# A change to a kernel

A Trainium2 kernel in Tile. Each change is traced through the code before it is run; then its result is given, and at the end why.

## The inputs

From the reference program:

~~~python
D_MODEL = 2048
BATCH = 1
SEQ = 512
DEPTH = 1
N_MIXERS = 4
PLE_DIM = 256
EPS = 1e-6
BLOCK = 128
SWA_HEADS = 32
SWA_KV_HEADS = 4
SWA_HEAD_DIM = 64
SWA_GROUP = SWA_HEADS // SWA_KV_HEADS
SWA_WIDTH = SWA_HEADS * SWA_HEAD_DIM
SWA_KV_WIDTH = SWA_KV_HEADS * SWA_HEAD_DIM
WINDOW = 128
REL_BUCKETS = 32
REL_MAX_DIST = 128
CONV_WIDTH = D_MODEL
CONV_TAPS = 3
SSM_WIDTH = D_MODEL
SSM_GROUP = 16
SSM_STATE = 64
SSM_GROUPS = SSM_WIDTH // SSM_GROUP
DT_MIN = 1e-3
DT_MAX = 1e-1
FOX_HEADS = 32
FOX_HEAD_DIM = 64
FOX_WIDTH = FOX_HEADS * FOX_HEAD_DIM
kernel_name = 'hybrid_swa_conv_s5_fox_trunk'
~~~

The reference program's inputs, by name, type and shape:

~~~text
x: float32 [1, 512, 2048]
p: float32 [1, 1, 512, 256]
norm_g: float32 [1, 2048]
final_g: float32 [2048]
rel_bias: float32 [32, 32]
swa_w_in: float32 [1, 2048, 4608]
swa_w_out: float32 [1, 2048, 2048]
swa_sinks: float32 [1, 32]
conv_w_in: float32 [0, 2048, 8192]
conv_kernel: float32 [0, 3, 2048]
conv_w_out: float32 [0, 2048, 2048]
ssm_w_in: float32 [0, 2048, 4096]
ssm_lam_re: float32 [0, 128, 64]
ssm_lam_im: float32 [0, 128, 64]
ssm_log_dt: float32 [0, 128]
ssm_b_re: float32 [0, 128, 64, 16]
ssm_b_im: float32 [0, 128, 64, 16]
ssm_c_re: float32 [0, 128, 16, 64]
ssm_c_im: float32 [0, 128, 16, 64]
ssm_d: float32 [0, 2048]
ssm_w_glu: float32 [0, 2048, 4096]
ssm_b_glu: float32 [0, 4096]
ssm_w_out: float32 [0, 2048, 2048]
fox_w_in: float32 [0, 2048, 8192]
fox_w_fg: float32 [0, 2048, 32]
fox_b_fg: float32 [0, 32]
fox_w_out: float32 [0, 2048, 2048]
ple_proj: float32 [1, 256, 2048]
ple_norm: float32 [1, 2048]
ple_gate: float32 [1, 2048, 2048]
~~~

## The kernel

This version passes the check below. Parts that the changes do not touch are left out, as marked.

~~~python
from contextlib import ExitStack
from functools import partial as partial_of
import numpy as np
import concourse.bass as bass
import concourse.tile as tile
from concourse import mybir
from concourse.masks import make_identity
from concourse._compat import with_exitstack
F32 = mybir.dt.float32
F32R = mybir.dt.float32r
AF = mybir.ActivationFunctionType
ALU = mybir.AluOpType
AX = mybir.AxisListType
PSUM = bass.MemoryType.PSUM
D = 2048
S = 512
P = 128
KC = D // P
NB = S // P
HEADS = 32
KVH = 4
HD = 64
PAIRS = HEADS // 2
TWOS = PAIRS // 2
HB = P // 2
UNITS = S // HB
BUCKETS = 32
MAX_DIST = 128
WINDOW = 128
PLE = 256
EPS = 1e-6
MASKED = -3.0e38
TOEP = 384
WARM = 34
PAD = 32
def bucket_of(dist):
    exact = BUCKETS // 2
    d = np.maximum(dist, 1).astype(np.float32)
    large = exact + (
        np.log(d / exact) / np.log(MAX_DIST / exact) * (BUCKETS - exact)
    ).astype(np.int32)
    large = np.minimum(large, BUCKETS - 1)
    return np.where(dist < exact, dist, large).astype(np.int32)
@with_exitstack
def trunk_kernel(ctx: ExitStack, tc: tile.TileContext, a: dict):
    nc = tc.nc
    def pool(name, bufs=1, **kw):
        return ctx.enter_context(tc.tile_pool(name=name, bufs=bufs, **kw))
    ctx.enter_context(tc.manual_schedule(engines={mybir.EngineType.PE, mybir.EngineType.SP}))
    const = pool("const")
    psum = pool("psum", bufs=2, space=PSUM)
    banks_s = ExitStack()
    others = {"s": banks_s.enter_context(tc.tile_pool(name="psum_s", bufs=2, space=PSUM))}
    const.tile([P, PAD], F32, name="pad")
    pn = const.tile([P, KC], F32, name="pn")
# ... lines 56 to 59 left out
    more = mid.enter_context(tc.tile_pool(name="more", bufs=KC // 2))
    def quarter(name):
        return whole.tile([P, 4, S], F32, tag="quarter", name=name)
    def bank(name, tag):
        return others.get(tag, psum).tile([P, 512], F32, tag=tag, name=name)
    WE = 1024
    class Weights:
        def __init__(self, ahead):
            self.srcs, self.ahead, self.raw, self.made = [], ahead, [], []
        def add(self, src):
            self.srcs.append(src)
        def load(self, upto):
            for i in range(len(self.raw), upto):
                self.raw.append(wpool.tile([P, WE], F32, tag="wraw", name=f"wraw{i}"))
                nc.sync.dma_start(self.raw[i], self.srcs[i])
        def _make(self, i):
            self.load(i + 1)
            raw = self.raw[i]
            hi = wpool.tile([P, WE], F32R, tag="whi", name=f"whi{i}")
            lo = wpool.tile([P, WE], F32R, tag="wlo", name=f"wlo{i}")
            nc.scalar.copy(hi, raw)
            nc.vector.tensor_sub(lo, raw, hi.bitcast(F32))
            self.made.append(tuple(t.rearrange("p (k c) -> p k c", k=8) for t in (hi, lo)))
        def get(self, i):
            while len(self.made) <= min(i + self.ahead, len(self.srcs) - 1):
                self._make(len(self.made))
            return self.made[i]
    W = Weights(ahead=2)
    def mm3(ps, sh, sl, mh, ml, first, last, more=False):
        nc.tensor.matmul(ps, sh, mh, start=first, stop=False, skip_group_check=more)
        nc.tensor.matmul(ps, sh, ml, start=False, stop=False, skip_group_check=more)
        nc.tensor.matmul(ps, sl, mh, start=False, stop=last, skip_group_check=more)
    sinkb = const.tile([P, PAIRS], F32, name="sinkb")
    ident = const.tile([P, P], F32, name="ident")
    make_identity(nc, ident)
    kvq = mid.enter_context(tc.tile_pool(name="kvq", bufs=1))
    rb = kvq.tile([P, S], F32, name="rb")
    pre = ExitStack()
    start_pool = pre.enter_context(tc.tile_pool(name="start", bufs=3))
    w0s = {0: start_pool.tile([P, 768], F32, tag="w0", name="w0_0")}
    nc.scalar.dma_start(w0s[0][:, 512:], a["w_first"][0][:, 512:])
    warm = const.tile([P, 1], F32, name="warm")
    nc.vector.memset(warm, 1.0)
    nc.scalar.activation(warm, warm, AF.Sqrt)
    ones = nc.const_aps.tensor(1.0, [P, P], mybir.dt.bfloat16)
    warm_ps = bank("warm_ps", "p")
    for _ in range(WARM):
        nc.tensor.matmul(warm_ps[:, :P], ones, ones, start=True, stop=True)
    xh, xl = [], []
    q_ps = {t: bank(f"qps{t}", "p") for t in range(2)}
    kt_ps = [bank(f"ktps{t}", "s") for t in range(2)]
    v_ps = [bank(f"vps{t}", "ttoo"[t]) for t in range(NB)]
    rstd1 = const.tile([P, NB], F32, name="rstd1")
    sclq = const.tile([P, UNITS], F32, name="sclq")
    ssq1 = const.tile([P, NB], F32, name="ssq1")
    def run(gen):
        for _ in gen:
            pass
    def rsqrt_mean(out, ssq, n, nm):
        w = out.shape[-1]
        ms = const.tile([P, w], F32, name=f"ms_{nm}")
        rt = const.tile([P, w], F32, name=f"rt_{nm}")
        y = const.tile([P, w], F32, name=f"y_{nm}")
        t = const.tile([P, w], F32, name=f"t_{nm}")
        nc.vector.tensor_scalar(ms, ssq, 1.0 / n, EPS, op0=ALU.mult, op1=ALU.add)
        nc.scalar.activation(rt, ms, AF.Sqrt)
        yield
        nc.vector.reciprocal(y, rt)
        nc.vector.tensor_mul(t, y, y)
        nc.vector.tensor_mul(t, t, ms)
        nc.vector.tensor_scalar(t, t, -0.5, 1.5, op0=ALU.mult, op1=ALU.add)
        nc.vector.tensor_mul(out, y, t)
    q_at = {int(0.5 + 3.516 * (c // 2)) - 2 + c % 2: c for c in range(2, PAIRS)}
    kinds, g = [], 0
    for m in range(2 * PAIRS - 2):
        if m in q_at:
            kinds.append(("q", q_at[m]))
        else:
            kinds.append(("g", g))
            g += 1
    for kind, c in kinds:
        for n in range(2):
            W.add(a["w_gate_in" if kind == "g" else "w_q"][c][:, n * WE : (n + 1) * WE])
    for k in range(KC):
        both = start_pool.tile([P, 2, 768], F32R, tag="w0s", name=f"w0s{k}")
        wh, wl = both[:, 0], both[:, 1]
        xg = start_pool.tile([P, S + 1], F32, tag="xr", name=f"xr{k}")
        nc.sync.dma_start(xg, a["xT"][k * P : (k + 1) * P, :])
        xr, g1 = xg[:, :S], xg[:, S:]
        w0 = w0s[0] if k == 0 else start_pool.tile([P, 768], F32, tag="w0", name=f"w0_{k}")
        cuts = [slice(512, 768), slice(0, 512)] if k == 0 else [slice(0, 768)]
        for c in cuts[-1:]:
            nc.sync.dma_start(w0[:, c], a["w_first"][k][:, c])
        room = acts if k < KC // 2 else more
        h = room.tile([P, S], F32R, tag="ah", name=f"xh{k}")
        l = room.tile([P, S], F32R, tag="al", name=f"xl{k}")
# ... lines 156 to 159 left out
        nc.vector.scalar_tensor_tensor(
            out=l, in0=xr, scalar=g1, in1=h.bitcast(F32), op0=ALU.mult, op1=ALU.subtract
        )
        for c in cuts[-1:]:
            nc.scalar.copy(wh[:, c], w0[:, c])
            nc.vector.tensor_sub(wl[:, c], w0[:, c], wh[:, c].bitcast(F32))
        xh.append(h)
        xl.append(l)
        f, e = k == 0, k == KC - 1
        qc = [slice(512 + t * P, 512 + (t + 1) * P) for t in range(2)]
        if f:
            for n, (sw, mx) in enumerate(((wh, h), (wl, h), (wh, l))):
                for t in range(2):
                    nc.tensor.matmul(q_ps[t], sw[:, qc[t]], mx, start=n == 0, stop=False)
        else:
            for t in range(2):
                mm3(q_ps[t], wh[:, qc[t]], wl[:, qc[t]], h, l, f, e)
        for t in range(2):
            c = slice(t * P, (t + 1) * P)
            mm3(kt_ps[t], wh[:, c], wl[:, c], h, l, f, e)
        for t in range(NB):
            c = slice(t * P, (t + 1) * P)
            for part in "hl" if f else "lh":
                if part == "h":
                    nc.tensor.matmul(v_ps[t], h[:, c], both[:, :, 256:512], start=f, stop=e, skip_group_check=True)
                else:
                    nc.tensor.matmul(
                        v_ps[t][:, :256], l[:, c], wh[:, 256:512], start=False, stop=False, skip_group_check=True
                    )
        if 3 <= k < 3 + NB:
            t = k - 3
            xn = quarter(f"xn{t}").rearrange("p k t -> p (k t)")
            nc.sync.dma_start(xn, a["x"][t * P : (t + 1) * P, :])
            nc.scalar.activation(xn, xn, AF.Square, accum_out=ssq1[:, t : t + 1])
        if k == 9:
            run(rsqrt_mean(rstd1, ssq1, D, "r1"))
            for e in range(2):
                for b in range(2):
                    nc.vector.tensor_scalar_mul(
                        sclq[HB * e : HB * e + HB].rearrange("p (n b) -> p n b", b=2)[:, :, b],
                        rstd1[HB * b : HB * b + HB], HD ** -0.5,
                    )
            rdram = tc.dram_tile([NB, P], F32, name="rdram")
            nc.gpsimd.dma_start(rdram.rearrange("t p -> p t"), rstd1)
            nc.gpsimd.dma_start(rb, rdram.rearrange("t p -> (t p)").partition_broadcast(P))
        if k == 10:
            for e in range(2):
                nc.sync.dma_start(sinkb[HB * e : HB * e + HB], a["sinks"][e].partition_broadcast(HB))
            nc.sync.dma_start(pn, a["ple_norm"])
    W.load(3)
    Q = {}
    def evac_q(c, ps):
        q = Q[c] = kvq.tile([P, UNITS, 2, HB], F32R, tag="q", name=f"q{c}", bufs=4)
        halves = slice(0, 64), slice(64, 128)
        for e in range(2):
            src = ps[halves[e]].rearrange("p (g q) -> p g q", q=HB)
            hi, lo = q[halves[e], :, e], q[halves[1 - e], :, e]
            nc.scalar.copy(hi, src)
            nc.vector.tensor_sub(lo, src, hi.bitcast(F32))
    for c in range(2):
        evac_q(c, q_ps[c])
    kt = [kvq.tile([P, S], F32, name=f"kt{t}") for t in range(2)]
    K = {}
    def make_key(h):
        t, e = divmod(h, 2)
        k = K[h] = kvq.tile([P, 2, S], F32R, tag="k", name=f"k{h}", bufs=2)
        same = slice(64 * e, 64 * e + 64)
        for o in (slice(0, 64), slice(64, 128)):
            nc.scalar.copy(k[o, 0], kt[t][same])
        for o in (slice(0, 64), slice(64, 128)):
            nc.vector.tensor_sub(k[o, 1], kt[t][same], k[same, 0].bitcast(F32))
    heads = lambda v: v.rearrange("p (h d) -> p h d", h=KVH)
    V = [kvq.tile([P, KVH, 2, HD], F32R, name=f"V{t}") for t in range(NB)]
    def split(dst, v):
        nc.scalar.copy(dst[:, :, 0, :], heads(v))
        nc.vector.tensor_sub(dst[:, :, 1, :], heads(v), dst[:, :, 0, :].bitcast(F32))
    nc.vector.tensor_mul(kt[0], kt_ps[0], rb)
    make_key(0)
    nc.vector.tensor_mul(kt[1], kt_ps[1], rb)
    full = quarter("values").rearrange("p k (t c) -> p (k t) c", t=2)
    values = [full[:, t] for t in range(NB)]
    for t in range(NB):
        nc.vector.tensor_scalar_mul(values[t], v_ps[t][:, :256], rstd1[:, t : t + 1])
        nc.vector.scalar_tensor_tensor(
            out=values[t], in0=v_ps[t][:, 256:], scalar=rstd1[:, t : t + 1], in1=values[t], op0=ALU.mult, op1=ALU.add
        )
    split(V[0], values[0])
    misc = quarter("misc")
    relb, tvec = misc[:HEADS, 1, :BUCKETS], misc[:HEADS, 2, :TOEP]
    nc.gpsimd.dma_start(relb, a["rel"])
    nc.gpsimd.memset(tvec, MASKED)
    exact = BUCKETS // 2
    bk = bucket_of(np.arange(WINDOW))
    nc.gpsimd.tensor_copy(tvec[:, P - 1 : P - 1 + exact], relb[:, :exact])
    for b in range(exact, BUCKETS):
        d = np.nonzero(bk == b)[0]
        if len(d):
            lo, n = P - 1 + int(d.min()), len(d)
            nc.gpsimd.tensor_copy(tvec[:, lo : lo + n], relb[:, b : b + 1].to_broadcast([HEADS, n]))
    tdram = tc.dram_tile([HEADS, TOEP], F32, name="tdram")
    nc.gpsimd.dma_start(tdram, tvec)
    pre.close()
    banks_s.close()
    spsum = mid.enter_context(tc.tile_pool(name="psum_w", bufs=1, space=PSUM))
    apool = mid.enter_context(tc.tile_pool(name="attn", bufs=1, reuse_waits="tile"))
    U, T, PT, O, gates, biases = {}, {}, {}, {}, {}, {}
    DV = apool.tile([P, NB - 1, 2, KVH * 2 * HD], F32R, name="DV")
    diffs = {}
    def make_diff(n):
        if n == 1:
            diffs["all"] = quarter("diffs").rearrange("p k t -> p (k t)")
        w = KVH * HD
        v = values[0] if n == 3 else diffs["all"][:, 3 * S + (n - 1) * w : 3 * S + n * w]
        lower, upper = slice(0, HB), slice(HB, P)
        nc.gpsimd.tensor_sub(v[lower], values[n][lower], values[n - 1][lower])
        nc.gpsimd.tensor_sub(v[upper], values[n - 1][upper], values[n][upper])
        dst = diffs["all"][:, (n - 1) * S : n * S].bitcast(F32R)
        split(dst.rearrange("p (h l d) -> p h l d", h=KVH, l=2), v)
    def spread_diff(n):
        src = diffs["all"][:, (n - 1) * S : n * S]
        for b in range(2):
            for o in range(2):
                nc.sync.dma_start(DV[HB * o : HB * o + HB, n - 1, b].bitcast(F32), src[HB * b : HB * b + HB])
    def first_chores(i):
        if i == 0:
            for n in range(1, NB):
                make_diff(n)
        if 1 <= i < NB:
            split(V[i], values[i])
            spread_diff(i)
    def load_bias(d):
        biases[d] = apool.tile([P, 2, P + HB], F32, tag="bias", name=f"bias{d}", bufs=2)
        for e in range(2):
            src = bass.AP(
                tensor=tdram.tensor, offset=tdram.offset + (4 * d + e) * TOEP + HB,
                ap=[[1, HB], [2 * TOEP, 2], [1, P + HB]],
            )
            nc.sync.dma_start(biases[d][HB * e : HB * e + HB], src)
    def scores(i):
        d, g = divmod(i, UNITS)
        odd = g % 2
        if g == 4 and d + 1 < TWOS:
            load_bias(d + 1)
        key = K[d // 2]
        first = max(g - 2, 0) * HB
        n = P if g < 2 else P + HB
        s_ps = spsum.tile([P, 2, S], F32, tag="w", name=f"s{i}")
        for u in range(2):
            st = Q[2 * d + u][:, g].rearrange("p e q -> p (e q)")
            nc.tensor.matmul(s_ps[:, u, : 2 * n], st, key[:, :, first : first + n], start=True, stop=True)
        t = apool.tile([P, 2, 4 + P + HB], F32, tag="t", name=f"t{i}", bufs=4)
        seen = t[:, :, 65:194] if odd else t[:, :, 0:129]
        pr = t[:, :, 65:193] if odd else t[:, :, 1:129]
        sink = 193 if odd else 0
        nc.gpsimd.tensor_copy(t[:, :, sink], sinkb[:, 2 * d : 2 * d + 2])
        bias = biases[d][:, :, ::-1]
        def add(out, in0, in1):
            nc.vector.scalar_tensor_tensor(
                out=out, in0=in0, scalar=sclq[:, g : g + 1], in1=in1, op0=ALU.mult, op1=ALU.add
            )
        if g < 2:
            if g == 0:
                nc.gpsimd.memset(t[:, :, 65:129], MASKED)
            n = HB * (g + 1)
            out = pr[:, :, :n]
            add(out, s_ps[:, :, :n], bias[:, :, 192 - n :])
            add(out, s_ps[:, :, P : P + n], out)
        else:
            add(t[:, :, 1:193], s_ps[:, :, :n], bias)
            add(t[:, :, 1:193], s_ps[:, :, n : 2 * n], t[:, :, 1:193])
            ends = t[:, :, 1:65], t[:, :, 129:193]
            nc.vector.tensor_max(ends[odd], ends[0], ends[1])
        sm = apool.tile([P, 24], F32, tag="sm", name=f"sm{i}", bufs=4)
        nc.vector.tensor_reduce(sm[:, 0:2], seen, axis=AX.X, op=ALU.max, negate=True)
        for u in range(2):
            su = seen[:, u, :]
            nc.scalar.activation(su, su, AF.Exp, bias=sm[:, u : u + 1], accum_out=sm[:, 2 + u : 3 + u])
        nc.vector.reciprocal(sm[:, 4:6], sm[:, 2:4])
        for u in range(2):
            nc.scalar.mul(pr[:, u], pr[:, u], sm[:, 4 + u : 5 + u])
        T[i] = pr
    def turn(i):
        d, g = divmod(i, UNITS)
        pr = T.pop(i)
        pt = bank(f"pt{i}", "t")[:, :256]
        for u in range(2):
            nc.tensor.transpose(pt[:, u * P : (u + 1) * P], pr[:, u, :], ident)
        r = apool.tile([P, 2, 256], F32R, tag="r", name=f"r{i}", bufs=2)
        nc.scalar.copy(r[:, 0], pt)
        nc.vector.tensor_sub(r[:, 1], pt, r[:, 0].bitcast(F32))
        own = None
        if g >= 2:
            own = apool.tile([P, 2, 256], F32R, tag="own", name=f"own{i}", bufs=2)
            rows = slice(0, P) if g % 2 else slice(0, HB)
            flat = lambda v: v[rows].rearrange("p l (u q) -> p (l u) q", q=HB)
            sign = -1 if g % 2 else 1
            nc.gpsimd.affine_select(
                out=flat(own), in_=flat(r).bitcast(F32), pattern=[[0, 8], [sign, HB]], compare_op=ALU.is_ge, fill=0.0,
                base=-HB - 1 if g % 2 else 0, channel_multiplier=-sign,
            )
            here, there = slice(HB, P), slice(0, HB)
            if g % 2 == 0:
                here, there = there, here
            nc.scalar.copy(own[there, 0], own[here, 1].bitcast(F32))
        PT[i] = (r, own)
    def weigh(i):
        d, g = divmod(i, UNITS)
        n, b = divmod(g, 2)
        kv = d // 2
        r, own = PT.pop(i)
        if g == 0:
            U[d] = apool.tile([P, 2, S], F32, tag="u", name=f"u{d}", bufs=3)
        if b == 0:
            O[d] = bank(f"o{i}", "o").rearrange("p (b u e q) -> p b u e q", b=2, u=2, e=2)
        ops = O[d]
        out = ops[:, b].rearrange("p u e q -> p (u e q)")
        first = V[0 if n == 0 else n - 1 + b][:, kv]
        for low in range(2):
            nc.tensor.matmul(out, first, r[:, low], start=low == 0, stop=own is None and low == 1)
        if own is not None:
            nc.tensor.matmul(
                out, DV[:, n - 1, b, kv * 2 * HD : (kv + 1) * 2 * HD], own[:, 0], start=False, stop=True
            )
        if b:
            tmp = apool.tile([P, 2, 2, HB], F32, tag="tmp", name=f"tmp{i}", bufs=1)
            dst = U[d][:, :, n * P : (n + 1) * P].rearrange("p u (b q) -> p b u q", b=2)
            for e, (o, x) in enumerate(((slice(0, 64), slice(64, 128)), (slice(64, 128), slice(0, 64)))):
                nc.scalar.copy(tmp[o], ops[x, :, :, e, :])
                nc.vector.tensor_add(dst[o], ops[o, :, :, e, :], tmp[o])
        if g == UNITS - 1:
            for c in (2 * d, 2 * d + 1):
                weighed.add(c)
                if c in open_gates:
                    due.append(c)
    weighed, open_gates, due = set(), set(), []
    ah, al = {}, {}
    def gate_value():
        c = due.pop(0)
        src = gates[c // 4][:, c % 4, :]
        nc.vector.tensor_mul(src, src, U[c // 2][:, c % 2])
    def silu(g, some):
        part = gates[g][:, some]
        nc.scalar.activation(part, part, AF.Silu)
        for c in range(4 * g + some.start, 4 * g + some.stop):
            open_gates.add(c)
            if c in weighed:
                due.append(c)
    def blk(t):
        return slice(t * P, (t + 1) * P)
    rooms = []
    ORDER_OUT, ORDER_PLE = (1, 7, 2, 6, 5, 3, 4), (2, 7, 1, 6, 5, 3, 4)
    summed, copies, adds = {}, [], []
    def block(nm, r, c, jj, m):
        return a[nm][2 * (c - 1) + jj, 4 * (r - 1) + m]
    SUMS = [("w_out", 7), ("w_out", 5), ("w_out", 6), ("ple_gate", 7), ("ple_gate", 5)]
    for nm, p in SUMS:
        for jj in range(2):
            for m in range(4):
                t = summed[nm, p, jj, m] = tc.dram_tile([P, WE], F32, name=f"{nm}_{p}_{jj}_{m}")
                first = {7: (1, 2), 5: (1, 1)}.get(p)
                copies.append((t, block(nm, *first, jj, m) if first else summed[nm, 7, jj, m]))
                adds.append((t, block(nm, *{7: (2, 2), 5: (1, 2), 6: (1, 1)}[p], jj, m)))
    SUM_STEPS = 2 * len(copies) + 6
    def sum_weights(i):
        if i % 2 == 0 and i // 2 < len(copies):
            nc.sync.dma_start(*copies[i // 2])
        elif i % 2 == 1 and 0 <= i // 2 - 3 < len(adds):
            nc.gpsimd.dma_start(*adds[i // 2 - 3], accum_op=ALU.add, max_dma_last_dim=8192)
    class Pieces:
        def __init__(self):
            self.specs, self.base, self.made, self.grown, self.due = [], {}, {}, {}, []
        def add(self, kind, srcs, key=None):
            self.specs.append((kind, srcs, key))
        def _prepare(self, i):
            kind, src, key = self.specs[i]
            if kind == "grow":
                t = self.grown[key]
                nc.gpsimd.dma_start(t, src, accum_op=ALU.add)
            else:
                if kind == "seed":
                    t = self.grown[key] = rooms[0].tile([P, WE], F32, tag="grown", name=f"grown{i}", bufs=8)
                else:
                    t = wpool.tile([P, WE], F32, tag="wraw", name=f"braw{i}")
                nc.sync.dma_start(t.rearrange("p (k c) -> p k c", k=2) if kind == "proj" else t, src)
            self.base[i] = t
        def _split(self, i):
            raw = self.base.pop(i)
            hi = wpool.tile([P, WE], F32R, tag="whi", name=f"bhi{i}")
            lo = wpool.tile([P, WE], F32R, tag="wlo", name=f"blo{i}")
            nc.scalar.copy(hi, raw)
            nc.vector.tensor_sub(lo, raw, hi.bitcast(F32))
            self.made[i] = tuple([t[:, :512], t[:, 512:]] for t in (hi, lo))
        def split_last(self, k, hi, lo):
            i = len(self.specs) - 8 + k
            raw = self.base.pop(i)
            nc.scalar.copy(hi, raw)
            nc.vector.tensor_sub(lo, raw, hi.bitcast(F32))
            self.made[i] = tuple([t[:, :512], t[:, 512:]] for t in (hi, lo))
        done = 0
        def ahead(self, i):
            last = len(self.specs) - 9
            for n in range(max(i, 0), min(i + 6, last) + 1):
                kind = self.specs[n][0]
                if n not in self.base and n >= self.done and kind != "grow" and (kind == "seed" or n <= i + 3):
                    self._prepare(n)
            while self.done <= min(i + 2, last):
                self._split(self.done)
                self.done += 1
        def get(self, i):
            self.ahead(i)
            key = self.specs[i][2]
            if key is not None:
                n = next((n for n in range(i + 1, len(self.specs)) if self.specs[n][2] == key), None)
                if n is not None:
                    self.due.append((i + 6, n))
            while self.due and self.due[0][0] <= i:
                self._prepare(self.due.pop(0)[1])
            return self.made.pop(i)
    B = Pieces()
    def add_stage(nm, order):
        at = {}
        def add_embeds(p, jj):
            if nm == "ple_gate" and p in (1, 5, 3, 4):
                j = jj + 2 * (p in (5, 3))
                B.add("proj", a["ple_proj"].rearrange("(k p) d -> p k d", p=P)[:, :, j * 512 : (j + 1) * 512])
# ... lines 485 to 504 left out
    class Forms:
        def __init__(self, quarters, nm):
            self.q, self.nm, self.made = quarters, nm, {}
        def steps(self, p):
            self.made[p] = []
            for h in range(2):
# ... lines 511 to 525 left out
                for n in range(2):
                    v = src[:, 2 * n : 2 * n + 2]
                    fh = acts.tile([P, 2, 256], F32R, tag="ah", name=f"fh{self.nm}{p}_{h}{n}")
                    fl = acts.tile([P, 2, 256], F32R, tag="al", name=f"fl{self.nm}{p}_{h}{n}")
# ... lines 530 to 541 left out
    def projections():
        for m, (kind, c) in enumerate(kinds):
            ps = bank(f"{kind}ps{c}", "p")
            for k in range(KC):
                if m == len(kinds) - 1 and k % 8 == 0:
                    B.ahead(k // 8 - 2)
                if m == len(kinds) - 1 and 2 <= k:
                    next(first_form, None)
                wh, wl = W.get(2 * m + k // 8)
                mm3(ps, wh[:, k % 8, :], wl[:, k % 8, :], xh[k], xl[k], k == 0, k == KC - 1)
                if k == KC - 1:
                    if kind == "q":
                        evac_q(c, ps)
                    else:
                        g = c // 4
                        if c % 4 == 0:
                            gates[g] = quarter(f"gate{g}")
                        nc.vector.tensor_mul(gates[g][:, c % 4, :], ps, rb)
                        if g == 3 and c % 4 >= 2:
                            silu(g, slice(0, 3) if c % 4 == 2 else slice(3, 4))
                        elif c % 4 == 3:
                            silu(g, slice(0, 4))
                yield
    proj = projections()
    during = ExitStack()
    during.enter_context(
        tc.manual_schedule(engines={getattr(mybir.EngineType, v) for v in ("PE", "SP", "Pool")})
    )
    load_bias(0)
    for _ in range(KC):
        next(proj)
    blocks = TWOS * UNITS
    left = KC * (len(kinds) - 1)
    for i in range(blocks + 3):
        if 2 <= i < blocks + 2:
            turn(i - 2)
        if 3 <= i:
            weigh(i - 3)
        if i < blocks:
            scores(i)
            first_chores(i)
            if i in (6, 20, 36):
                make_key(1 + i // 16)
        todo = left // (blocks + 2 - i) if i < blocks + 2 else 0
        left -= todo
        for n in range(todo):
            if n == 5 and due:
                gate_value()
            next(proj)
        if i < blocks:
            for n in range(i * SUM_STEPS // blocks, (i + 1) * SUM_STEPS // blocks):
                sum_weights(n)
    for _ in proj:
# ... lines 595 to 598 left out
    mid.close()
    others["s"] = pool("psum_s2", space=PSUM, bufs=2, reuse_waits="tile")
    late = pool("late", reuse_waits="tile")
    rooms.append(late)
    x1 = [late.tile([P, NB, 512], F32, name=f"x1_{j}") for j in range(4)]
    fg = late.tile([P, D], F32, name="fg")
    pTh = late.tile([P, 2, S], F32R, name="pTh")
    pTl = late.tile([P, 2, S], F32R, name="pTl")
    ssq2 = const.tile([P, NB, 4], F32, name="ssq2")
    ssq3 = const.tile([P, NB, 5], F32, name="ssq3")
    chain = {}
    def banks(p, jj, nm):
        if p in (6, 5, 3):
            return chain[jj]
        tag = ("to" if p in (7, 2) else "sp")[jj]
        ps = [bank(f"{nm}{p}_{jj}_{tb}", tag) for tb in range(2)]
        if p == 1:
            chain[jj] = ps
        return ps
    later = []
    def some_later(parts):
        for _ in range(-(-len(later) // parts)):
            later.pop(0)()
    def unit(p, jj, at, forms, todo):
        ps = banks(p, jj, forms.nm)
        f = forms.made[p]
        first = p not in (6, 5, 3)
# ... lines 626 to 635 left out
    def load_x(j):
        nc.sync.dma_start(x1[j], a["x"].rearrange("(t p) d -> p t d", p=P)[:, :, j * 512 : (j + 1) * 512])
    def partial(nm):
        return late.tile([P, 2, 2, 512], F32, tag="partial", name=nm, bufs=2)
    def squares(t, j):
        junk = late.tile([P, 512], F32, tag="junk", name=f"junk{j}_{t}", bufs=3)
        nc.scalar.activation(junk, x1[j][:, t, :], AF.Square, accum_out=ssq2[:, t, j : j + 1])
    hT = {}
    def turn(kp, th, tag):
        g = kp // 2
        if g not in hT:
            hT[g] = quarter(f"hT{g}")
        tp = bank(f"tp{kp}_{th}", tag)
        for n in range(2):
            k = 2 * kp + n
            for tb in range(2):
                src = x1[k // 4][:, 2 * th + tb, (k % 4) * P : (k % 4 + 1) * P]
                nc.tensor.transpose(tp[:, (2 * n + tb) * P : (2 * n + tb + 1) * P], src, ident)
        for n in range(2):
            k = 2 * kp + n
            nc.scalar.mul(hT[g][:, k % 4, th * 256 : th * 256 + 256], tp[:, n * 256 : n * 256 + 256], pn[:, k : k + 1])
# ... lines 657 to 664 left out
        for (j, t), sign in whither:
# ... lines 666 to 681 left out
            def todo():
                part = x_at.get((p, jj, next(calls)))
                if part is not None:
                    load_x(part)
                next(nxt, None)
                if p == 4:
                    for tag in "to":
                        if turns:
                            turn(*turns.pop(0), tag)
                    if jj:
                        next(ple_first, None)
# ... lines 693 to 705 left out
    rstd2 = const.tile([P, NB], F32, name="rstd2")
    ss2 = const.tile([P, NB], F32, name="ss2")
    pT = wpool.tile([P, WE], F32, tag="wraw", name="pT").rearrange("p (k t) -> p k t", k=2)
# ... lines 709 to 711 left out
    done = {t: 0 for t in range(NB)}
    def embed(t, w, tag, c=slice(0, 512)):
        e_ps = bank(f"e{t}_{done[t]}", tag)
        for k in range(2):
            mm3(e_ps[:, c], pTh[:, k, blk(t)], pTl[:, k, blk(t)], w[0][k][:, c], w[1][k][:, c], k == 0, k == 1)
        return e_ps
    def gated(t, j, zin, z, e_ps, c=slice(0, 512)):
        n = done[t]
        done[t] += 1
# ... lines 721 to 732 left out
    def gain(j):
        return fg[:, j * 512 : (j + 1) * 512]
    def by_gain(t, j):
        nc.vector.tensor_mul(x1[j][:, t, :], x1[j][:, t, :], gain(j))
    def store(t, j, queue=nc.sync):
        queue.dma_start(a["out"][t * P : (t + 1) * P, j * 512 : (j + 1) * 512], x1[j][:, t, :])
    def row(t, j, yn):
        xt = x1[j][:, t, :]
        nc.vector.scalar_tensor_tensor(out=xt, in0=xt, scalar=yn, in1=gain(j), op0=ALU.mult, op1=ALU.mult)
    s2, s7 = partial("s2"), partial("s7")
    turns = [(kp, 1) for kp in range(4)]
    def gate(p, jj, ps, e):
        zs = []
        for tb in range(2):
# ... lines 747 to 759 left out
            else:
                zs.append((tb, 2 + jj, ps[tb], late.tile([P, 512], F32, tag="junk", name=f"z{jj}_{tb}", bufs=3)))
        return [gated(*z, e[z[0]]) for z in zs]
    def gate_later(*v):
        later[:0] = [partial_of(run, z) for z in gate(*v)]
    spare = late.tile([P, 2 * WE], F32R, name="spare")
    rooms4 = {}
    early = {(5, 0, 3): 0, (5, 1, 2): 1, (5, 1, 3): 2, (3, 0, 1): 3, (3, 0, 3): 4, (3, 1, 0): 5, (3, 1, 2): 6}
    def split_last(k):
        if k == 0:
            B.split_last(k, spare[:, :WE], spare[:, WE:])
            return
        if k % 2:
            rooms4[(k - 1) // 2] = quarter(f"last{k}").rearrange("p k t -> p (k t)").bitcast(F32R)
        lo = late.tile([P, WE], F32R, tag="grown", name=f"low{k}", bufs=8)
        B.split_last(k, rooms4[(k - 1) // 2][:, (k - 1) % 2 * WE : ((k - 1) % 2 + 1) * WE], lo)
# ... lines 776 to 809 left out
    f = ple_forms.made[4]
    def block(jj, tb, tag, e_tag, c=slice(0, 512)):
        ps = bank(f"last{jj}_{tb}_{c.start}", tag)
        for k in range(8):
            fh, fl = f[k // 2]
            bh, bl = B.made[at_ple[4, jj] + k // 2]
            mm3(ps[:, c], fh[:, k % 2, blk(tb)], fl[:, k % 2, blk(tb)], bh[k % 2][:, c], bl[k % 2][:, c], k == 0, k == 7)
        e_ps = embed(2 + tb, w[jj], e_tag, c)
        z = s2[:, jj, tb, c]
        def opened():
            nc.vector.tensor_sub(z, ps[:, c], z)
            return gated(2 + tb, jj, z, z, e_ps, c)
        return opened
# ... lines 823 to 830 left out
    yn2 = const.tile([P, 3], F32, name="yn2")
    ssum = const.tile([P, 3], F32, name="ssum")
# ... lines 833 to 868 left out
    base, ms, rt, im, ys, nw, yn = (const.tile([P, 1], F32, name=f"{v}_3") for v in ("base", "ms", "rt", "im", "ys", "nw", "yn"))
# ... lines 870 to 883 left out
    by = late.tile([P, 512], F32, tag="junk", name="by", bufs=3)[:, :256]
# ... lines 885 to 893 left out
    def scaled(out, x):
        nc.vector.tensor_scalar(out, x, ys, nw, op0=ALU.mult, op1=ALU.mult)
# ... lines 896 to 906 left out
def laid_out(i):
    f = lambda v: np.ascontiguousarray(v)
    w = np.asarray(i["swa_w_in"])[0]
    tiles = lambda v: f(v.reshape(KC, P, -1, P).transpose(2, 1, 0, 3).reshape(-1, P, KC * P))
    quads = lambda v: f(
        np.asarray(v).reshape(8, 2, P, 4, 512).transpose(3, 0, 2, 1, 4).reshape(4, 8, P, 1024)
    )
    qw = HEADS * HD
    kvw = KVH * HD
    x = np.asarray(i["x"])[0]
    cols = lambda v: f(np.asarray(v).reshape(KC, P).T)
    return {
        "x": f(x),
        "xT": f(np.concatenate([x.T, np.asarray(i["norm_g"][0])[:, None]], axis=1)),
        "w_first": f(
            np.concatenate([w[:, qw : qw + 2 * kvw], w[:, : 2 * P]], axis=1).reshape(KC, P, 768)
        ),
        "w_q": tiles(w[:, :qw]),
        "w_gate_in": tiles(w[:, qw + 2 * kvw :]),
        "w_out": quads(np.asarray(i["swa_w_out"])[0]),
        "ple_gate": quads(np.asarray(i["ple_gate"])[0]),
        "ple_norm": cols(i["ple_norm"][0]),
        "final_g": f(i["final_g"]),
        "rel": f(np.asarray(i["rel_bias"]).T),
        "sinks": f(np.asarray(i["swa_sinks"])[0].reshape(PAIRS, 2).T),
        "pT": f(np.asarray(i["p"])[0, 0].T.reshape(2, P, S).transpose(1, 0, 2)),
        "ple_proj": f(np.asarray(i["ple_proj"])[0]),
    }
def kernel(**inputs):
    import concourse.bacc as _bacc
    from concourse.bass_utils import run_bass_kernel_spmd as _run
    nc = _bacc.Bacc("TRN2", target_bir_lowering=False, num_devices=1, dynamic_dma_scratch_size=8192)
    arrays, aps = {}, {}
    for name, v in laid_out(inputs).items():
        arrays[f"in_{name}"] = v
        aps[name] = nc.dram_tensor(f"in_{name}", v.shape, mybir.dt.from_np(v.dtype), kind="ExternalInput").ap()
    aps["out"] = nc.dram_tensor("out_0", (S, D), F32, kind="ExternalOutput").ap()
    with tile.TileContext(nc) as tc, tc.manual_schedule(engines={mybir.EngineType.PE}):
        trunk_kernel(tc, aps)
    r = _run(nc, [arrays], core_ids=[0])
    return r.results[0]["out_0"].reshape(1, S, D)
~~~

## The check

Each version is built for the chip and then run in the instruction-level simulator with its race detector on. The run must end, and the outputs must be finite and agree with the reference within bounds. A version can fail by a data race, a semaphore race, a deadlock, NaN or inf, wrong values, a read of memory that it has not written, or a refusal by the build. The simulator fills memory that was never written with NaN and refuses most reads of bytes that still belong to an earlier tile. Tile gives a tile its slot at its first write; tiles of one tag take their slots in the order in which the code first writes them, while other ready work may be reordered; a deadlock over slots is found when the kernel is built.

## Change 1, to the kernel above

~~~diff
--- before.py
+++ after.py
@@ -21,9 +21,11 @@
 KVH = 4
 HD = 64
 PAIRS = HEADS // 2
-TWOS = PAIRS // 2
+GROUP = HEADS // KVH
 HB = P // 2
-UNITS = S // HB
+QB = P // GROUP
+STEP = 2 * QB
+STEPS = S // STEP
 BUCKETS = 32
 MAX_DIST = 128
 WINDOW = 128
@@ -89,7 +91,7 @@
         nc.tensor.matmul(ps, sh, mh, start=first, stop=False, skip_group_check=more)
         nc.tensor.matmul(ps, sh, ml, start=False, stop=False, skip_group_check=more)
         nc.tensor.matmul(ps, sl, mh, start=False, stop=last, skip_group_check=more)
-    sinkb = const.tile([P, PAIRS], F32, name="sinkb")
+    sinkb = const.tile([P, KVH], F32, name="sinkb")
     ident = const.tile([P, P], F32, name="ident")
     make_identity(nc, ident)
     kvq = mid.enter_context(tc.tile_pool(name="kvq", bufs=1))
@@ -110,7 +112,6 @@
     kt_ps = [bank(f"ktps{t}", "s") for t in range(2)]
     v_ps = [bank(f"vps{t}", "ttoo"[t]) for t in range(NB)]
     rstd1 = const.tile([P, NB], F32, name="rstd1")
-    sclq = const.tile([P, UNITS], F32, name="sclq")
     ssq1 = const.tile([P, NB], F32, name="ssq1")
     def run(gen):
         for _ in gen:
@@ -129,14 +130,10 @@
         nc.vector.tensor_mul(t, t, ms)
         nc.vector.tensor_scalar(t, t, -0.5, 1.5, op0=ALU.mult, op1=ALU.add)
         nc.vector.tensor_mul(out, y, t)
-    q_at = {int(0.5 + 3.516 * (c // 2)) - 2 + c % 2: c for c in range(2, PAIRS)}
-    kinds, g = [], 0
-    for m in range(2 * PAIRS - 2):
-        if m in q_at:
-            kinds.append(("q", q_at[m]))
-        else:
-            kinds.append(("g", g))
-            g += 1
+    kinds, upto = [], {"q": 2, "g": 0}
+    for kind in "qq" + "gqqqqgg" * (KVH - 1) + "ggggggg":
+        kinds.append((kind, upto[kind]))
+        upto[kind] += 1
     for kind, c in kinds:
         for n in range(2):
             W.add(a["w_gate_in" if kind == "g" else "w_q"][c][:, n * WE : (n + 1) * WE])
@@ -193,33 +190,41 @@
             nc.scalar.activation(xn, xn, AF.Square, accum_out=ssq1[:, t : t + 1])
         if k == 9:
             run(rsqrt_mean(rstd1, ssq1, D, "r1"))
-            for e in range(2):
-                for b in range(2):
-                    nc.vector.tensor_scalar_mul(
-                        sclq[HB * e : HB * e + HB].rearrange("p (n b) -> p n b", b=2)[:, :, b],
-                        rstd1[HB * b : HB * b + HB], HD ** -0.5,
-                    )
             rdram = tc.dram_tile([NB, P], F32, name="rdram")
             nc.gpsimd.dma_start(rdram.rearrange("t p -> p t"), rstd1)
             nc.gpsimd.dma_start(rb, rdram.rearrange("t p -> (t p)").partition_broadcast(P))
         if k == 10:
-            for e in range(2):
-                nc.sync.dma_start(sinkb[HB * e : HB * e + HB], a["sinks"][e].partition_broadcast(HB))
+            for h in range(GROUP):
+                nc.sync.dma_start(sinkb[QB * h : QB * h + QB], a["sinks"][h].partition_broadcast(QB))
             nc.sync.dma_start(pn, a["ple_norm"])
     W.load(3)
-    Q = {}
+    Q, raw_q = {}, {}
     def evac_q(c, ps):
-        q = Q[c] = kvq.tile([P, UNITS, 2, HB], F32R, tag="q", name=f"q{c}", bufs=4)
+        kv, u = divmod(c, 4)
+        for n in range(2):
+            if u == 0:
+                raw_q[kv, n] = kvq.tile([P, 4, S // 2], F32, tag="rawq", name=f"rawq{kv}_{n}", bufs=3)
+            here = slice(n * (S // 2), (n + 1) * (S // 2))
+            nc.vector.tensor_mul(raw_q[kv, n][:, u], ps[:, here], rb[:, here])
+    def make_q(n):
+        kv, b = divmod(n, NB)
+        q = Q[n] = kvq.tile([P, P // QB, GROUP, QB], F32R, tag="q", name=f"q{n}", bufs=2)
         halves = slice(0, 64), slice(64, 128)
+        src = raw_q[kv, b // 2][:, :, b % 2 * P : b % 2 * P + P].rearrange("p u (g q) -> p g u q", q=QB)
+        at = q.rearrange("p g (u e) q -> p g u e q", e=2)
         for e in range(2):
-            src = ps[halves[e]].rearrange("p (g q) -> p g q", q=HB)
-            hi, lo = q[halves[e], :, e], q[halves[1 - e], :, e]
-            nc.scalar.copy(hi, src)
-            nc.vector.tensor_sub(lo, src, hi.bitcast(F32))
+            nc.scalar.copy(at[halves[e], :, :, e], src[halves[e]])
+        for e in range(2):
+            hi = at[halves[e], :, :, e].bitcast(F32)
+            nc.vector.tensor_sub(at[halves[1 - e], :, :, e], src[halves[e]], hi)
     for c in range(2):
         evac_q(c, q_ps[c])
     kt = [kvq.tile([P, S], F32, name=f"kt{t}") for t in range(2)]
     K = {}
+    def scaled_key(t):
+        nc.vector.scalar_tensor_tensor(
+            out=kt[t], in0=kt_ps[t], scalar=HD ** -0.5, in1=rb, op0=ALU.mult, op1=ALU.mult
+        )
     def make_key(h):
         t, e = divmod(h, 2)
         k = K[h] = kvq.tile([P, 2, S], F32R, tag="k", name=f"k{h}", bufs=2)
@@ -233,9 +238,9 @@
     def split(dst, v):
         nc.scalar.copy(dst[:, :, 0, :], heads(v))
         nc.vector.tensor_sub(dst[:, :, 1, :], heads(v), dst[:, :, 0, :].bitcast(F32))
-    nc.vector.tensor_mul(kt[0], kt_ps[0], rb)
+    scaled_key(0)
     make_key(0)
-    nc.vector.tensor_mul(kt[1], kt_ps[1], rb)
+    scaled_key(1)
     full = quarter("values").rearrange("p k (t c) -> p (k t) c", t=2)
     values = [full[:, t] for t in range(NB)]
     for t in range(NB):
@@ -287,47 +292,58 @@
         if 1 <= i < NB:
             split(V[i], values[i])
             spread_diff(i)
-    def load_bias(d):
-        biases[d] = apool.tile([P, 2, P + HB], F32, tag="bias", name=f"bias{d}", bufs=2)
-        for e in range(2):
+    def load_bias(kv):
+        biases[kv] = apool.tile([P, P + HB], F32, tag="bias", name=f"bias{kv}", bufs=2)
+        for h in range(GROUP):
             src = bass.AP(
-                tensor=tdram.tensor, offset=tdram.offset + (4 * d + e) * TOEP + HB,
-                ap=[[1, HB], [2 * TOEP, 2], [1, P + HB]],
+                tensor=tdram.tensor, offset=tdram.offset + (GROUP * kv + h) * TOEP + HB, ap=[[1, QB], [1, P + HB]]
             )
-            nc.sync.dma_start(biases[d][HB * e : HB * e + HB], src)
+            nc.sync.dma_start(biases[kv][QB * h : QB * h + QB], src)
+    def where(i):
+        kv, j = divmod(i, STEPS)
+        g, half = divmod(j, 2)
+        return kv, j, g, 2 * half
     def scores(i):
-        d, g = divmod(i, UNITS)
+        kv, j, g, s = where(i)
         odd = g % 2
-        if g == 4 and d + 1 < TWOS:
-            load_bias(d + 1)
-        key = K[d // 2]
-        first = max(g - 2, 0) * HB
-        n = P if g < 2 else P + HB
+        if j == 8 and kv + 1 < KVH:
+            load_bias(kv + 1)
+        key = K[kv]
+        q = Q[i // 4]
         s_ps = spsum.tile([P, 2, S], F32, tag="w", name=f"s{i}")
+        n = (HB, P)[g] if g < 2 else P + QB
         for u in range(2):
-            st = Q[2 * d + u][:, g].rearrange("p e q -> p (e q)")
+            st = q[:, (2 * i + u) % (P // QB)].rearrange("p h q -> p (h q)")
+            first = 0 if g < 2 else (g - 2) * HB + (s + u) * QB
             nc.tensor.matmul(s_ps[:, u, : 2 * n], st, key[:, :, first : first + n], start=True, stop=True)
         t = apool.tile([P, 2, 4 + P + HB], F32, tag="t", name=f"t{i}", bufs=4)
         seen = t[:, :, 65:194] if odd else t[:, :, 0:129]
         pr = t[:, :, 65:193] if odd else t[:, :, 1:129]
         sink = 193 if odd else 0
-        nc.gpsimd.tensor_copy(t[:, :, sink], sinkb[:, 2 * d : 2 * d + 2])
-        bias = biases[d][:, :, ::-1]
-        def add(out, in0, in1):
-            nc.vector.scalar_tensor_tensor(
-                out=out, in0=in0, scalar=sclq[:, g : g + 1], in1=in1, op0=ALU.mult, op1=ALU.add
-            )
+        bias = biases[kv][:, ::-1]
+        nc.gpsimd.tensor_copy(t[:, :, sink], sinkb[:, kv : kv + 1].to_broadcast([P, 2]))
         if g < 2:
             if g == 0:
                 nc.gpsimd.memset(t[:, :, 65:129], MASKED)
-            n = HB * (g + 1)
             out = pr[:, :, :n]
-            add(out, s_ps[:, :, :n], bias[:, :, 192 - n :])
-            add(out, s_ps[:, :, P : P + n], out)
+            for u in range(2):
+                at = (2 - g) * HB - (s + u) * QB
+                nc.vector.tensor_add(out[:, u], s_ps[:, u, :n], bias[:, at : at + n])
+            nc.vector.tensor_add(out, s_ps[:, :, n : 2 * n], out)
         else:
-            add(t[:, :, 1:193], s_ps[:, :, :n], bias)
-            add(t[:, :, 1:193], s_ps[:, :, n : 2 * n], t[:, :, 1:193])
-            ends = t[:, :, 1:65], t[:, :, 129:193]
+            fold = HB if odd or s else 2 * QB
+            if s:
+                nc.gpsimd.memset(t[:, :, 1 : 1 + (s + 1) * QB], MASKED)
+            else:
+                nc.gpsimd.memset(t[:, 1, 1 : 1 + QB], MASKED)
+            nc.gpsimd.memset(t[:, :, 1 + s * QB + n : 1 + P + fold], MASKED)
+            w = t.shape[-1]
+            at = 1 + s * QB
+            out = t[:, 0, at : at + n]
+            out = bass.AP(tensor=out.tensor, offset=out.offset, ap=[out.ap[0], [w + QB, 2], [1, n]])
+            nc.vector.tensor_add(out, s_ps[:, :, :n], bias[:, :n].unsqueeze(1).to_broadcast([P, 2, n]))
+            nc.vector.tensor_add(out, s_ps[:, :, n : 2 * n], out)
+            ends = t[:, :, 1 : 1 + fold], t[:, :, 129 : 129 + fold]
             nc.vector.tensor_max(ends[odd], ends[0], ends[1])
         sm = apool.tile([P, 24], F32, tag="sm", name=f"sm{i}", bufs=4)
         nc.vector.tensor_reduce(sm[:, 0:2], seen, axis=AX.X, op=ALU.max, negate=True)
@@ -339,7 +355,7 @@
             nc.scalar.mul(pr[:, u], pr[:, u], sm[:, 4 + u : 5 + u])
         T[i] = pr
     def turn(i):
-        d, g = divmod(i, UNITS)
+        kv, j, g, s = where(i)
         pr = T.pop(i)
         pt = bank(f"pt{i}", "t")[:, :256]
         for u in range(2):
@@ -349,45 +365,43 @@
         nc.vector.tensor_sub(r[:, 1], pt, r[:, 0].bitcast(F32))
         own = None
         if g >= 2:
-            own = apool.tile([P, 2, 256], F32R, tag="own", name=f"own{i}", bufs=2)
-            rows = slice(0, P) if g % 2 else slice(0, HB)
-            flat = lambda v: v[rows].rearrange("p l (u q) -> p (l u) q", q=HB)
+            own = apool.tile([P, 256], F32R, tag="own", name=f"own{i}", bufs=2)
+            places = slice(0, HB), slice(HB, P)
+            here = places[g % 2]
+            cols = lambda v: v.rearrange("p (u h q) -> p u h q", u=2, q=QB)
             sign = -1 if g % 2 else 1
-            nc.gpsimd.affine_select(
-                out=flat(own), in_=flat(r).bitcast(F32), pattern=[[0, 8], [sign, HB]], compare_op=ALU.is_ge, fill=0.0,
-                base=-HB - 1 if g % 2 else 0, channel_multiplier=-sign,
-            )
-            here, there = slice(HB, P), slice(0, HB)
-            if g % 2 == 0:
-                here, there = there, here
-            nc.scalar.copy(own[there, 0], own[here, 1].bitcast(F32))
+            for low in range(2):
+                nc.gpsimd.affine_select(
+                    out=cols(own[places[g % 2 ^ low]]), in_=cols(r[here, low].bitcast(F32)),
+                    pattern=[[sign * QB, 2], [0, GROUP], [sign, QB]], compare_op=ALU.is_ge, fill=0.0,
+                    base=sign * s * QB - g % 2, channel_multiplier=-sign,
+                )
         PT[i] = (r, own)
     def weigh(i):
-        d, g = divmod(i, UNITS)
+        kv, j, g, s = where(i)
         n, b = divmod(g, 2)
-        kv = d // 2
         r, own = PT.pop(i)
-        if g == 0:
-            U[d] = apool.tile([P, 2, S], F32, tag="u", name=f"u{d}", bufs=3)
-        if b == 0:
-            O[d] = bank(f"o{i}", "o").rearrange("p (b u e q) -> p b u e q", b=2, u=2, e=2)
-        ops = O[d]
-        out = ops[:, b].rearrange("p u e q -> p (u e q)")
+        if j == 0:
+            U[kv] = apool.tile([P, 4, S], F32, tag="u", name=f"u{kv}", bufs=2)
+        if j % 2 == 0:
+            O[kv] = bank(f"o{i}", "o").rearrange("p (g u e q) -> p g u e q", u=4, e=2, q=QB)
+        ops = O[kv]
+        out = ops[:, s : s + 2].rearrange("p g u e q -> p (g u e q)")
         first = V[0 if n == 0 else n - 1 + b][:, kv]
         for low in range(2):
             nc.tensor.matmul(out, first, r[:, low], start=low == 0, stop=own is None and low == 1)
         if own is not None:
             nc.tensor.matmul(
-                out, DV[:, n - 1, b, kv * 2 * HD : (kv + 1) * 2 * HD], own[:, 0], start=False, stop=True
+                out, DV[:, n - 1, b, kv * 2 * HD : (kv + 1) * 2 * HD], own, start=False, stop=True
             )
-        if b:
-            tmp = apool.tile([P, 2, 2, HB], F32, tag="tmp", name=f"tmp{i}", bufs=1)
-            dst = U[d][:, :, n * P : (n + 1) * P].rearrange("p u (b q) -> p b u q", b=2)
+        if s:
+            tmp = apool.tile([P, 4, 4, QB], F32, tag="tmp", name=f"tmp{i}", bufs=1)
+            dst = U[kv][:, :, g * HB : (g + 1) * HB].rearrange("p u (g q) -> p g u q", q=QB)
             for e, (o, x) in enumerate(((slice(0, 64), slice(64, 128)), (slice(64, 128), slice(0, 64)))):
                 nc.scalar.copy(tmp[o], ops[x, :, :, e, :])
                 nc.vector.tensor_add(dst[o], ops[o, :, :, e, :], tmp[o])
-        if g == UNITS - 1:
-            for c in (2 * d, 2 * d + 1):
+        if j == STEPS - 1:
+            for c in range(4 * kv, 4 * kv + 4):
                 weighed.add(c)
                 if c in open_gates:
                     due.append(c)
@@ -396,7 +410,7 @@
     def gate_value():
         c = due.pop(0)
         src = gates[c // 4][:, c % 4, :]
-        nc.vector.tensor_mul(src, src, U[c // 2][:, c % 2])
+        nc.vector.tensor_mul(src, src, U[c // 4][:, c % 4])
     def silu(g, some):
         part = gates[g][:, some]
         nc.scalar.activation(part, part, AF.Silu)
@@ -568,10 +582,11 @@
         tc.manual_schedule(engines={getattr(mybir.EngineType, v) for v in ("PE", "SP", "Pool")})
     )
     load_bias(0)
-    for _ in range(KC):
+    for _ in range(2 * KC):
         next(proj)
-    blocks = TWOS * UNITS
-    left = KC * (len(kinds) - 1)
+    make_q(0)
+    blocks = KVH * STEPS
+    left = KC * (len(kinds) - 2)
     for i in range(blocks + 3):
         if 2 <= i < blocks + 2:
             turn(i - 2)
@@ -580,6 +595,8 @@
         if i < blocks:
             scores(i)
             first_chores(i)
+            if i % 4 == 1 and i + 4 < blocks:
+                make_q(i // 4 + 1)
             if i in (6, 20, 36):
                 make_key(1 + i // 16)
         todo = left // (blocks + 2 - i) if i < blocks + 2 else 0
@@ -928,14 +945,14 @@
         "ple_norm": cols(i["ple_norm"][0]),
         "final_g": f(i["final_g"]),
         "rel": f(np.asarray(i["rel_bias"]).T),
-        "sinks": f(np.asarray(i["swa_sinks"])[0].reshape(PAIRS, 2).T),
+        "sinks": f(np.asarray(i["swa_sinks"])[0].reshape(KVH, GROUP).T),
         "pT": f(np.asarray(i["p"])[0, 0].T.reshape(2, P, S).transpose(1, 0, 2)),
         "ple_proj": f(np.asarray(i["ple_proj"])[0]),
     }
 def kernel(**inputs):
     import concourse.bacc as _bacc
     from concourse.bass_utils import run_bass_kernel_spmd as _run
-    nc = _bacc.Bacc("TRN2", target_bir_lowering=False, num_devices=1, dynamic_dma_scratch_size=8192)
+    nc = _bacc.Bacc("TRN2", target_bir_lowering=False, num_devices=1, dynamic_dma_scratch_size=4096)
     arrays, aps = {}, {}
     for name, v in laid_out(inputs).items():
         arrays[f"in_{name}"] = v
~~~

### Trace

1. Diff in order.
   - Constants: GROUP=8, QB=16, STEP=32, STEPS=16.
   - `sinkb` becomes [128,4]; `sclq` goes.
   - `kinds` is rebuilt from a string.
   - Step k==10 loads eight sink bands of 16 partitions.
   - `evac_q` now writes `raw_q` (tag "rawq", 4 KiB, bufs 3). A new `make_q` splits it into tag "q" (4 KiB, bufs 2).
   - `scaled_key` folds in HD**-0.5.
   - `load_bias` is per kv, 8 DMAs into [128,192].
   - `scores` covers 32 queries by 8 heads; it has new memsets and a hand-built AP on `t`.
   - `turn` writes `own` [128,256] by two affine_selects.
   - `weigh` uses `U` [128,4,512] bufs 2, with a re-cut `O` and `tmp`.
   - The driver makes 32 first `next(proj)` calls, then `make_q(0)`, and later `make_q` where `i % 4 == 1`.
   - The sinks layout changes; DMA scratch drops from 8192 to 4096.

2. `kinds`: "qq" + 3×"gqqqqgg" + "ggggggg" is 2+21+7 = 30 entries. The q count runs 2..15 and g runs 0..15, so every column chunk occurs once. Positions: m=0,1 are q2,q3; m=2 is g0; m=3..6 are q4..q7; m=10..13 are q8..q11; m=17..20 are q12..q15. The last is g15, which still meets the `g == 3` branches. This closes.

3. Space: q goes 16→8 KiB, rawq adds 12, U goes 12→16, bias 3→1.5, own 4→2, scratch 8→4. The net is about +0.5 KiB, less some bytes in `const`. The pools `whole`, `acts` and `wpool` open in omitted lines, so no total can be formed, and the growth is small.

4. Bias addressing: tile element [p,c] is tvec[64+p+c], at most 64+15+191 = 270, below 384. Reversed, column c' means distance 128+q−c'. For g≥2 the query is g·64+(s+u)·16+q and the key is (g−2)·64+(s+u)·16+c', giving distance 128+q−c', which agrees. For g<2, `at = (2 - g) * HB - (s + u) * QB` gives g·64+(s+u)·16+q−c, also right. The range ends at 192 at most (g=0: 128+64; g=1: 64+128).

5. Score shapes: n=144 gives 288 columns of one 512-column bank per u. The last key slice starts at 5·64+48 = 368 and ends at 512. Both fit.

6. Are all columns of `seen` written for g≥2? With s=0, u=0 fills 1..144 and u=1 fills 17..160. The memsets cover u=1 at 1..16 and columns 145 up to 160 (even g) or 192 (odd g). With s=2, memsets cover 1..48 and 177..192, then adds fill 33..176 (u=0) and 49..192 (u=1). The AP step `w + QB` = 212 moves one u row plus 16, still inside the partition. Sinks at 0 or 193 are untouched by memsets, whose end 193 is exclusive. The even fold reads 1..32 and 129..160 for s=0, all written. This closes.

7. Operand rules. `tensor_mul(raw_q.., ps, rb)` has one PSUM input, and so does `scaled_key`; the Trainium skill's PSUM page allows VectorE one tensor input from PSUM. The tensor_sub in `make_q` reads both inputs from `halves[e]`, the same starting quadrant. GpSimd memsets, copies and affine_selects touch only SBUF. Nothing illegal appears here.

8. `Q` slots: `make_q(n+1)` comes at i=4n+1 and takes the slot of Q[n−1], last read by scores at i=4n−1. Calls at i=1,5,…,57 make Q[1]..Q[15]; i=61 is stopped by `i + 4 < blocks`. All sixteen exist before their `Q[i // 4]`. As for rawq, rawq1_1 needs the slot of rawq0_0, whose last reader is `make_q(1)` at i=1, traced before chunk q4 is evacuated. No slot cycle shows.

9. Who writes the bytes that `make_q` reads? It reads `raw_q[kv, b // 2][:, :, ...]`, all four u planes. Plane u is written only by `evac_q(4*kv + u)`, called in `projections` at k==15 of that chunk. For kv=0, q0 and q1 come from `q_ps`, and q2 and q3 from the first 32 `next(proj)` calls: the 32nd runs m=1, k=15 with its evacuation before the yield. `make_q(0)` is therefore covered.

10. For kv=1, is q7 evacuated before `make_q(4)`, which is called at i=13 (13%4=1, 13//4+1=4)? After the first 32 calls, chunk m finishes at step (m−1)·16. q7 is m=6, so its evacuation is in step 80. The pace is `todo = left // (blocks + 2 - i)` with left=448 and divisor 66−i. 448//66=6, 442//65=6, and so on to 382//55=6 and 376//54=6 at i=12. After i=0..12 that is 13·6 = 78 steps.

11. In iteration 13 the order is `scores(i)`, `first_chores(i)`, `make_q(i // 4 + 1)`, and only then `for n in range(todo)` with `next(proj)`. The steps of i=13 are 79..84, so step 80 comes after `make_q(4)` has been traced. At that call `raw_q[1,0][:, 3]` has no writer: q4, q5 and q6 (steps 32, 48, 64) have filled planes 0..2 only. Can Tile put the later write first? Dependencies follow trace order, so the later `evac_q(7)` becomes a write after this read, and nothing makes the copy wait for it.

12. What do those bytes hold? The rawq tag takes its slots as rawq0_0, rawq0_1, rawq1_0, so rawq1_0 is the first user of the third slot. Plane 3 there has been written by nobody under this tag. `nc.scalar.copy(at[halves[e], :, :, e], src[halves[e]])` reads it on every schedule. The result enters Q[4] as heads 6 and 7 of kv=1.

13. The same count for the other groups. kv=2: q11 is m=13, step 192; before i=29 there are 84+15·7 = 189 steps, so `make_q(8)` is also early. kv=3: q15 is m=20, step 304; before i=45 there are 84+31·7 = 301. Each misses by two or three steps. `make_q(5)` at i=17 comes after step 80 and is whole.

14. Remaining places, briefly. `own`: for even g, r's high part goes to rows 0..63 and low to 64..127; odd g swaps, so all 128 rows are written before the matmul. `O` is allocated at even j, and slices 0:2 and 2:4 are both filled before the `if s` evacuation. The closing zero tests (base s·16, or −s·16−1 for odd g) match the fold's ownership. `U` with bufs 2 holds kv and kv+1; gate chunks g0..g3 are evacuated well before U[2] is needed.

15. Weighing: the arithmetic of the new tiling holds. The first certain fault, met on any schedule, is `make_q(4)` reading the fourth plane of rawq1_0 before its only writer is traced. The memory there is unwritten, so the forecast is a read of never-written memory; if the read itself is not stopped, NaN would follow into the scores.

Verdict before the run: it reads memory that it has not written, or goes out of bounds (chance of passing: 4 in 100).

### Result

The version read memory that it had not written, or went out of bounds.

~~~text
RuntimeError: Attempt to read data for sbuf tensor rawq1_0_1236 (id: 167) accessed memory that's partially uninitialized
~~~

## Trying a fix

Steps 9 to 13 found this fault. `rawq1_0_1236` is `raw_q[1, 0]`: `make_q(4)`, traced at i=13 after 78 steps, reads its plane 3 before `evac_q(7)` writes it in step 80. The line `if i % 4 == 1 and i + 4 < blocks:` is early; `make_q(8)` and `make_q(12)` share the slip.

~~~diff
--- before.py
+++ after.py
@@ -596,5 +596,5 @@
             scores(i)
             first_chores(i)
-            if i % 4 == 1 and i + 4 < blocks:
+            if i % 4 == 2 and i + 4 < blocks:
                 make_q(i // 4 + 1)
             if i in (6, 20, 36):
~~~

At i=14, 30 and 46 the traced steps are 84, 196 and 308, past the needed 80, 192 and 304. i=2 to 58 still makes Q[1] to Q[15], each before its scores. The rawq slots are freed by i=2, 18 and 34, before the evacuations of q4, q8 and q12 at i=5, 22 and 38. No space is added. What remains is a later fault that the early stop hid, such as an order over slots or a wrong mask. Chance of passing: 82 in 100.

The patched version passed the check.

The run confirms that moving all fifteen calls in the loop one iteration later, the three early ones among them, cures the fault. It does not test the three early ones apart, and the patched version was not run on a chip. No tile or barrier is added. `make_q` gives up one iteration of its lead: Q[n] is now traced two iterations before its first scores instead of three. Calling `make_q` after the iteration's `next(proj)` loop would also mend the order by count, but was not tried.

## Why change 1 failed

The rule that decides the case is the code's trace order: a read depends only on writes traced before it, so a write traced later cannot supply its bytes. Before the change `evac_q` built a whole `Q[c]` from one chunk, and a score traced too early would have found no entry in `Q`. The tile `raw_q[kv, n]` exists from its first plane on, so nothing stops an early reader of the fourth. A chip would be harmed: in program order queries 0 to 127 of heads 6 and 7 of kv=1 would be built from whatever SBUF held (not run).

The trace in hindsight. Steps 10 to 12 decided it, and they hold. The early calls of step 13 for kv=2 and kv=3 recount to 189 against 192 and 301 against 304. The first run stopped before them, and the patched version has neither. Step 3 could form no space total because pools open in left-out lines; the failing version got through the build, and the patched one keeps the same tiles.

To carry over. When a consumer called at fixed loop indices reads a tile that a paced generator fills piece by piece, count the generator steps traced before each call against the step that writes the last piece, for every group.
